# Stick-breaking attention: running total split into two float32r parts for the suffix matmuls

A Trainium2 kernel in raw Bass, reviewed for correctness before it was run.

## The reference

~~~python
import math
import jax, jax.numpy as jnp
from jax import lax
import numpy as np
D_MODEL = 1024
BATCH = 1
SEQ = 1024
DEPTH = 1
CHUNK = 64
Q_BLOCK = 128
SB_HEADS = 8
SB_HEAD_DIM = 64
SB_WIDTH = SB_HEADS * SB_HEAD_DIM
CA_HEADS = 8
CA_HEAD_DIM = 64
CA_WIDTH = CA_HEADS * CA_HEAD_DIM
CA_LEFT_CHUNKS = 8
CA_BAND = (CA_LEFT_CHUNKS + 1) * CHUNK
CA_PAD = CA_LEFT_CHUNKS * CHUNK
REL_CLIP = 128
N_REL = 2 * REL_CLIP + 1
IN_COLS = 3 * SB_WIDTH + 3 * CA_WIDTH + 2 * D_MODEL
PEER_HEADS = 8
PEER_N_KEYS = 128
PEER_N_EXPERTS = PEER_N_KEYS * PEER_N_KEYS
PEER_QUERY_DIM = 256
PEER_HALF = PEER_QUERY_DIM // 2
PEER_TOPK = 16
PEER_TOKEN_BLOCK = 128
RMS_EPS = 1e-6
NEG_INF = -1e30
kernel_name = "hybrid_stickbreak_chunkattn_peer"
def rmsnorm(x, g):
    xf = x.astype(jnp.float32)
    y = xf * lax.rsqrt(jnp.mean(xf * xf, axis=-1, keepdims=True) + RMS_EPS)
    return (y * g.astype(jnp.float32)).astype(x.dtype)
def split_in_proj(p):
    widths = (SB_WIDTH,) * 3 + (CA_WIDTH,) * 3 + (D_MODEL, D_MODEL)
    cuts = np.cumsum(widths)[:-1].tolist()
    return jnp.split(p, cuts, axis=-1)
def stick_breaking_attention(q, k, v):
    B, S, H, Dh = q.shape
    scale = 1.0 / math.sqrt(Dh)
    kf = k.astype(jnp.float32)
    vf = v.astype(jnp.float32)
    key_pos = jnp.arange(S)
    def one_block(i):
        start = i * Q_BLOCK
        qb = lax.dynamic_slice_in_dim(q, start, Q_BLOCK, axis=1).astype(jnp.float32)
        z = jnp.einsum('bqhd,bkhd->bhqk', qb, kf) * scale
        qpos = start + jnp.arange(Q_BLOCK)
        causal = (key_pos[None, :] < qpos[:, None])[None, None]
        log_1m = jnp.where(causal, jax.nn.log_sigmoid(-z), 0.0)
        after = lax.cumsum(log_1m, axis=3, reverse=True) - log_1m
        w = jnp.where(causal, jnp.exp(jax.nn.log_sigmoid(z) + after), 0.0)
        return jnp.einsum('bhqk,bkhd->bqhd', w, vf)
    out = lax.map(one_block, jnp.arange(S // Q_BLOCK))
    return jnp.moveaxis(out, 0, 1).reshape(B, S, H, Dh)
def chunked_rel_attention(q, k, v, rel_table):
    B, S, H, Dh = q.shape
    scale = 1.0 / math.sqrt(Dh)
    kp = jnp.pad(k, ((0, 0), (CA_PAD, 0), (0, 0), (0, 0)))
    vp = jnp.pad(v, ((0, 0), (CA_PAD, 0), (0, 0), (0, 0)))
    rel = jnp.arange(CHUNK)[:, None] + CA_PAD - jnp.arange(CA_BAND)[None, :]
    bias = rel_table.astype(jnp.float32)[:, jnp.clip(rel, -REL_CLIP, REL_CLIP) + REL_CLIP]
    def one_chunk(c):
        start = c * CHUNK
        qc = lax.dynamic_slice_in_dim(q, start, CHUNK, axis=1).astype(jnp.float32)
        kb = lax.dynamic_slice_in_dim(kp, start, CA_BAND, axis=1).astype(jnp.float32)
        vb = lax.dynamic_slice_in_dim(vp, start, CA_BAND, axis=1).astype(jnp.float32)
        s = jnp.einsum('bqhd,bkhd->bhqk', qc, kb) * scale + bias[None]
        valid = (start - CA_PAD + jnp.arange(CA_BAND)) >= 0
        s = jnp.where(valid[None, None, None, :], s, NEG_INF)
        p = jax.nn.softmax(s, axis=-1)
        return jnp.einsum('bhqk,bkhd->bqhd', p, vb)
    out = lax.map(one_chunk, jnp.arange(S // CHUNK))
    return jnp.moveaxis(out, 0, 1).reshape(B, S, H, Dh)
def peer_ffn(h, w_query, sub_keys, expert_u, expert_v):
    B, S, D = h.shape
    tokens = h.reshape(B * S // PEER_TOKEN_BLOCK, PEER_TOKEN_BLOCK, D)
    keys_f = sub_keys.astype(jnp.float32)
    def one_block(xb):
        xf = xb.astype(jnp.float32)
        q = (xb @ w_query).astype(jnp.float32).reshape(PEER_TOKEN_BLOCK, PEER_HEADS, 2, PEER_HALF)
        scores = jnp.einsum('thpc,hpnc->thpn', q, keys_f)
        top_v, top_i = lax.top_k(scores, PEER_TOPK)
        cand_v = (top_v[:, :, 0, :, None] + top_v[:, :, 1, None, :]).reshape(
            PEER_TOKEN_BLOCK, PEER_HEADS, PEER_TOPK * PEER_TOPK)
        cand_i = (top_i[:, :, 0, :, None] * PEER_N_KEYS + top_i[:, :, 1, None, :]).reshape(
            PEER_TOKEN_BLOCK, PEER_HEADS, PEER_TOPK * PEER_TOPK)
        best_v, best_pos = lax.top_k(cand_v, PEER_TOPK)
        expert_idx = jnp.take_along_axis(cand_i, best_pos, axis=-1)
        g = jax.nn.softmax(best_v, axis=-1)
        u = expert_u[expert_idx].astype(jnp.float32)
        a = jax.nn.gelu(jnp.einsum('thkd,td->thk', u, xf), approximate=False)
        vsel = expert_v[expert_idx].astype(jnp.float32)
        return jnp.einsum('thk,thkd->td', g * a, vsel).astype(xb.dtype)
    out = lax.map(one_block, tokens)
    return out.reshape(B, S, D)
def setup_inputs(seed: int = 0) -> dict:
    key = jax.random.key(seed)
    ks = jax.random.split(key, 16)
    f32 = jnp.float32
    nrm = lambda k, shape, s: jax.random.normal(k, shape, f32) * s
    return {
        "x": nrm(ks[0], (BATCH, SEQ, D_MODEL), 1.0),
        "norm_mix": 1.0 + nrm(ks[1], (DEPTH, D_MODEL), 0.02),
        "w_in": nrm(ks[2], (DEPTH, D_MODEL, IN_COLS), D_MODEL ** -0.5),
        "w_sb_proj": nrm(ks[3], (DEPTH, SB_WIDTH, D_MODEL), SB_WIDTH ** -0.5),
        "w_ca_proj": nrm(ks[4], (DEPTH, CA_WIDTH, D_MODEL), CA_WIDTH ** -0.5),
        "ca_rel_bias": nrm(ks[5], (DEPTH, CA_HEADS, N_REL), 0.5),
        "w_out": nrm(ks[6], (DEPTH, D_MODEL, D_MODEL), D_MODEL ** -0.5),
        "norm_ffn": 1.0 + nrm(ks[7], (DEPTH, D_MODEL), 0.02),
        "peer_w_query": nrm(ks[8], (DEPTH, D_MODEL, PEER_HEADS * PEER_QUERY_DIM), D_MODEL ** -0.5),
        "peer_sub_keys": nrm(ks[9], (DEPTH, PEER_HEADS, 2, PEER_N_KEYS, PEER_HALF), PEER_HALF ** -0.5),
        "peer_u": nrm(ks[10], (DEPTH, PEER_N_EXPERTS, D_MODEL), D_MODEL ** -0.5),
        "peer_v": nrm(ks[11], (DEPTH, PEER_N_EXPERTS, D_MODEL), 0.5),
        "norm_final": 1.0 + nrm(ks[12], (D_MODEL,), 0.02),
    }
def reference(x, norm_mix, w_in, w_sb_proj, w_ca_proj, ca_rel_bias, w_out, norm_ffn,
              peer_w_query, peer_sub_keys, peer_u, peer_v, norm_final):
    B, S, _ = x.shape
    for layer in range(DEPTH):
        h = rmsnorm(x, norm_mix[layer])
        proj = h @ w_in[layer]
        q_sb, k_sb, v_sb, q_ca, k_ca, v_ca, gate_sb, gate_ca = split_in_proj(proj)
        sb4 = lambda t: t.reshape(B, S, SB_HEADS, SB_HEAD_DIM)
        ca4 = lambda t: t.reshape(B, S, CA_HEADS, CA_HEAD_DIM)
        o_sb = stick_breaking_attention(sb4(q_sb), sb4(k_sb), sb4(v_sb)).reshape(B, S, SB_WIDTH)
        o_ca = chunked_rel_attention(ca4(q_ca), ca4(k_ca), ca4(v_ca),
                                     ca_rel_bias[layer]).reshape(B, S, CA_WIDTH)
        br_sb = (o_sb.astype(x.dtype) @ w_sb_proj[layer]).astype(jnp.float32)
        br_ca = (o_ca.astype(x.dtype) @ w_ca_proj[layer]).astype(jnp.float32)
        merged = (jax.nn.sigmoid(gate_sb.astype(jnp.float32)) * br_sb
                  + jax.nn.sigmoid(gate_ca.astype(jnp.float32)) * br_ca)
        x = x + merged.astype(x.dtype) @ w_out[layer]
        h2 = rmsnorm(x, norm_ffn[layer])
        x = x + peer_ffn(h2, peer_w_query[layer], peer_sub_keys[layer],
                         peer_u[layer], peer_v[layer])
    return rmsnorm(x, norm_final)
_drawn_inputs = setup_inputs
def setup_inputs(seed=0):
    import zlib
    import numpy as np
    out = dict(_drawn_inputs(seed))
    spreads = {}
    factors = {}
    for name, (base, spread) in spreads.items():
        noise = np.random.default_rng([zlib.crc32(name.encode()), seed]).standard_normal(out[name].shape)
        drawn = base * np.exp(spread * noise) if base else spread * noise
        out[name] = __import__('jax').numpy.asarray(drawn.astype(out[name].dtype))
    for name, factor in factors.items():
        out[name] = (out[name] * factor).astype(out[name].dtype)
    return out
~~~

## The kernel before

This version passed the check below.

Parts that the change does not touch are left out, as marked.

~~~python
from contextlib import ExitStack
import concourse.bass as bass
from concourse import mybir
ALU = mybir.AluOpType
ACT = mybir.ActivationFunctionType
F32 = mybir.dt.float32
F32R = mybir.dt.float32r
I32 = mybir.dt.int32
U32 = mybir.dt.uint32
AX_X = mybir.AxisListType.X
P = 128
D = 1024
S = 1024
NB = S // P
NC = D // P
HD = 64
HEADS = 8
WIDTH = HEADS * HD
NCT = WIDTH // P
HALF = 512
EPS = 1e-6
MASKED = -1e30
CHUNK = 64
LOWEST = -3.0e38
BAND = 5 * P
REL = 128
NREL = 2 * REL + 1
EXT = BAND + P
PH = 8
NK = 128
NS = 2 * PH
TOPK = 16
NEXP = NK * NK
EXP_AND_LN = 6
NSEL = PH * TOPK
# ... lines 36 to 39 left out
def normalise_and_project(nc, x, norm_mix, w_in, rel_reversed, ident, h_hi, h_lo, qkT_dram, v_dram, ext_dram, bias_dram):
    XR = 4
    COLS = HALF // 2
    RAW = 3
    PER_ATT = 3 * WIDTH // COLS
    CHUNKS = 2 * PER_ATT
    UNITS = 4
    with ExitStack() as ctx:
        def sb(name, shape, dt=F32):
            return ctx.enter_context(nc.sbuf_tensor(name, shape, dt))
        def sem(name):
            return ctx.enter_context(nc.semaphore(name))
# ... lines 52 to 68 left out
        turned = ctx.enter_context(nc.psum_tensor("turned", [P, 2, NC, P], F32))
        acc = ctx.enter_context(nc.psum_tensor("proj_acc", [P, UNITS, HALF], F32))
# ... lines 71 to 93 left out
        def _(sp):
# ... lines 95 to 98 left out
            for j in range(XR):
                sp.dma_start(xt[:, j, :], x_rows[j]).then_inc(x_in[j], 16)
            sp.dma_start(g1[:, :], norm_mix[0].rearrange("(c p) -> p c", p=P), allow_slow_non_contiguous=True).then_inc(g1_in, 16)
            for k in range(2):
                load_w(k)
# ... lines 104 to 112 left out
            for head in range(HEADS):
                sp.dma_start(bias_dram[head], ext_dram[head:head + 1, :].to_broadcast([P, EXT])).then_inc(window_out, 16)
            sp.wait_ge(window_out, 16 * HEADS)
            sp.wait_ge(hidden_set, 1)
# ... lines 117 to 122 left out
        def _(pool):
            nc.gpsimd.memset(hidden[:, :, :], MASKED).then_inc(hidden_set, 1)
            for k in range(CHUNKS):
                a, n, part = k // PER_ATT, k % PER_ATT // 2, k % 2
# ... lines 127 to 179 left out
        def _(dve):
            nc.vector.memset(eps[:, :], EPS).then_inc(eps_set, 1)
            def rest_of_w(k):
                dve.wait_ge(w_hi_set, k + 1)
                nc.vector.tensor_tensor(w_lo[:, k % 2, :, :], w[:, k % RAW, :, :], w_hi[:, k % 2, :, :].bitcast(F32), ALU.subtract).then_inc(w_lo_set, 1)
            def scale_x(i):
                dve.wait_ge(rooted, i + 1)
# ... lines 187 to 191 left out
            def whole_h(b):
# ... lines 193 to 195 left out
                nc.vector.tensor_tensor(h[:, b % 2, :, :], turned[:, b % 2, :, :],
                                        g1[:, :].unsqueeze(2).to_broadcast([P, NC, P]), ALU.mult).then_inc(h_set, 1)
            def rest_of_h(b):
                tokens = slice(b * P, (b + 1) * P)
                dve.wait_ge(h_hi_set, b + 1)
                nc.vector.tensor_tensor(h_lo[:, :, tokens], h[:, b % 2, :, :], h_hi[:, :, tokens].bitcast(F32), ALU.subtract).then_inc(h_lo_set, 1)
            scale_x(0)
            dve.wait_ge(g1_in, 16)
# ... lines 204 to 219 left out
            dve.wait_ge(ext_set, 2)
            nc.vector.tensor_scalar(ext[:, 0:EXT - NREL], ext[:, 0:EXT - NREL], rel[:, 0:1], None, ALU.add).then_inc(ext_set, 1)
            for k in range(CHUNKS):
                for u in range(UNITS):
                    if u == 1 and 1 <= k < CHUNKS - 1:
                        rest_of_w(k + 1)
                    if not is_v(k):
                        dve.wait_ge(staged, k * UNITS + u + 1)
                        dve.wait_ge(rest_stored[u], 16 * rests(k))
                        nc.vector.scalar_tensor_tensor(stage_lo[:, u, :].bitcast(F32R), acc[:, u, :], scale(k), stage[:, u, :],
                                                       op0=ALU.mult, op1=ALU.subtract).then_inc(rest_staged, 1)
        @block.tensor
        def _(pe):
            def turn_x(b):
# ... lines 234 to 236 left out
                for c in range(NC):
                    mm = nc.tensor.transpose(turned[:, b % 2, c, :], xs[:, b % XR, c * P:(c + 1) * P], ident[:, :])
                mm.then_inc(x_turned, 1)
            def unit(k, u):
# ... lines 241 to 258 left out
                                              w_hi[:, slot, c, :], w_lo[:, slot, c, :], c == 0, c == NC - 1)
                mm.then_inc(acc_full, 1)
            for b in range(NB):
                turn_x(b)
            for k in range(CHUNKS):
                for u in range(UNITS):
                    unit(k, u)
def load_queries_and_keys(sp, qk, qk_in, qkT_dram, attention, i):
    for h in range(2):
        for n in range(2):
            sp.dma_start(qk[:, h, n, :, :].bitcast(F32),
                         qkT_dram[attention, n, :, bass.ds(i * P + h * HD, HD), :].rearrange("s c t -> c s t")).then_inc(qk_in[h], 16)
def stick_breaking(nc, qkT_dram, v_dram, neg_suffix_r, neg_ones, ident_r, masked_r, oT_dram, ca_qk, ca_qk_in):
    LARGE = 30.0
    SLOTS = 6
    PARTS = 3
    WSLOTS = 3
    AHEAD = 4
    STEPS = [(t, j, max(0, j - 4 * t) * P) for t in range(2) for j in range(4 * t + 3, -1, -1)]
    NSTEP = 2 * len(STEPS)
    step = [(h, *STEPS[i]) for i in range(len(STEPS)) for h in range(2)]
    LAST = [n for n, (h, t, j, c0) in enumerate(step) if j == 0]
    with ExitStack() as ctx:
        def sb(name, shape, dt=F32):
            return ctx.enter_context(nc.sbuf_tensor(name, shape, dt))
        def sem(name):
            return ctx.enter_context(nc.semaphore(name))
        qk = sb("sb_qk", [HD, 2, 2, 2, S], F32R)
        v = sb("sb_v", [P, 2, NB, HD])
        low = sb("sb_low", [P, SLOTS, HALF])
        soft = sb("sb_soft", [P, SLOTS, HALF])
        soft_hi = sb("sb_soft_hi", [P, PARTS, HALF], F32R)
        soft_lo = sb("sb_soft_lo", [P, PARTS, HALF], F32R)
        wts = sb("sb_wts", [P, WSLOTS, HALF])
        total = sb("sb_total", [P, 2, HALF])
        out = sb("sb_out", [HD, 2, HALF])
        zeros = sb("sb_zeros", [P, P])
        z = ctx.enter_context(nc.psum_tensor("sb_z", [P, SLOTS, HALF], F32))
        o = ctx.enter_context(nc.psum_tensor("sb_o", [HD, 2, HALF], F32))
        qk_in = [sem("sb_qk_in0"), sem("sb_qk_in1")]
        v_in = [sem("sb_v_in0"), sem("sb_v_in1")]
        passed = sem("sb_passed")
        z_set, low_set, exp_set, log_set = sem("sb_z_set"), sem("sb_low_set"), sem("sb_exp"), sem("sb_log")
        soft_set, total_set, after_set = sem("sb_soft"), sem("sb_total"), sem("sb_after")
        hi_set, lo_set = sem("sb_soft_hi_set"), sem("sb_soft_lo_set")
        wts_set, wts_used, o_copied = sem("sb_wts"), sem("sb_wts_used"), sem("sb_copied")
        o_stored = [sem("sb_stored0"), sem("sb_stored1")]
        zeros_set = sem("sb_zeros_set")
        PAIRS = HEADS // 2
        block = ctx.enter_context(nc.Block())
        @block.sync
        def _(sp):
            def turn(i):
                sp.wait_ge(z_set, NSTEP * i)
                load_queries_and_keys(sp, qk, qk_in, qkT_dram, 0, i)
                for h in range(2):
                    sp.wait_ge(wts_used, NSTEP * i)
                    sp.sem_inc(passed, 1)
                    sp.dma_start(v[:, h, :, :], v_dram[0, :, bass.ds(i * P + h * HD, HD)].rearrange("(b p) d -> p b d", p=P)).then_inc(v_in[h], 16)
            turn(0)
            load_queries_and_keys(sp, ca_qk, ca_qk_in, qkT_dram, 1, 0)
            with sp.Fori(1, PAIRS) as i:
                turn(i)
        @block.gpsimd
        def _(pool):
            nc.gpsimd.memset(zeros[:, :], 0.0).then_inc(zeros_set, 1)
            pool.wait_ge(zeros_set, 1)
            def turn(i):
                for n, (h, t, j, c0) in enumerate(step):
                    first = j == 4 * t + 3
                    if j > 0:
                        old = HALF if first else max(0, j + 1 - 4 * t) * P
                        pool.wait_ge(soft_set, NSTEP * i + n + 1)
                        pool.wait_ge(after_set, NSTEP * i + n + 1)
                        s = soft[:, n % SLOTS, :]
                        if old < HALF:
                            last = nc.gpsimd.tensor_tensor(total[:, h, old:], total[:, h, old:], s[:, old:], ALU.add)
                        if old > c0:
                            last = nc.gpsimd.tensor_tensor(total[:, h, c0:old], s[:, c0:old], zeros[:, :], ALU.add)
                        last.then_inc(total_set, 1)
                    if j == 0:
                        k = LAST.index(n)
                        pool.wait_ge(o_copied, 4 * i + k + 1)
                        pool.dma_start(oT_dram[0, bass.ds(i * P + h * HD, HD), t * HALF:(t + 1) * HALF],
                                       out[:, k % 2, :]).then_inc(o_stored[k % 2], 16)
            turn(0)
            with pool.Fori(1, PAIRS) as i:
                turn(i)
            for k in range(2):
                pool.wait_ge(o_stored[k], 16 * 2 * PAIRS)
        def adds_before(n):
            return sum(1 for (h, t, j, c0) in step[:n] if j > 0)
        TOTALS = adds_before(NSTEP)
        @block.tensor
        def _(pe):
            def scores(i, n):
                h, t, j, c0 = step[n]
                if n < 2:
                    pe.wait_ge(qk_in[h], 32 * i + 32)
                pe.wait_ge(wts_set, NSTEP * i + n - SLOTS + 1 if n >= SLOTS else NSTEP * i)
                diag = j >= 4 * t
                keys, queries = slice(j * P, (j + 1) * P), slice(t * HALF + c0, (t + 1) * HALF)
                mm = split_matmul(nc, z[:, n % SLOTS, c0:], qk[:, h, 1, 0, keys], qk[:, h, 1, 1, keys],
                                  qk[:, h, 0, 0, queries], qk[:, h, 0, 1, queries], True, True)
                if diag:
                    mm = nc.tensor.matmul(z[:, n % SLOTS, c0:c0 + P], ident_r[:, :], masked_r[:, :], start=False, stop=True,
                                          skip_group_check=True)
                mm.then_inc(z_set, 1)
            def after(i, n):
                h, t, j, c0 = step[n]
                pe.wait_ge(lo_set, NSTEP * i + n + 1)
                for part in (soft_hi, soft_lo):
                    mm = nc.tensor.matmul(z[:, n % SLOTS, c0:], neg_suffix_r[:, :], part[:, n % PARTS, c0:],
                                          start=False, stop=True, skip_group_check=True)
                if j < 4 * t + 3:
                    old = max(0, j + 1 - 4 * t) * P
                    pe.wait_ge(total_set, TOTALS * i + adds_before(n - 1))
                    mm = nc.tensor.matmul(z[:, n % SLOTS, old:], neg_ones[:, :], total[:, h, old:],
                                          start=False, stop=True, skip_group_check=True)
                mm.then_inc(after_set, 1)
            def values(i, n):
                h, t, j, c0 = step[n]
                pe.wait_ge(wts_set, NSTEP * i + n + 1)
                if j == 4 * t + 3:
                    pe.wait_ge(o_copied, 4 * i + (h + 1 if t else 0))
                    pe.wait_ge(v_in[h], 16 * i + 16)
                mm = nc.tensor.matmul(o[:, h, c0:], v[:, h, j, :], wts[:, n % WSLOTS, c0:],
                                      start=(j == 4 * t + 3), stop=(j == 0), skip_group_check=True)
                mm.then_inc(wts_used, 1)
            def turn(i):
                for n in range(AHEAD):
# ... lines 390 to 402 left out
        def _(act):
            def log_part(i, n):
                h, t, j, c0 = step[n]
                act.wait_ge(low_set, NSTEP * i + n + 1)
                s = low[:, n % SLOTS, c0:]
                nc.scalar.activation(s, s, ACT.Exp).then_inc(exp_set, 1)
                act.wait_ge(exp_set, NSTEP * i + n + 1)
                nc.scalar.activation(s, s, ACT.Ln, bias=1.0).then_inc(log_set, 1)
            def weights(i, n):
                h, t, j, c0 = step[n]
                act.wait_ge(after_set, NSTEP * i + n + 1)
                if n >= WSLOTS:
                    act.wait_ge(wts_used, NSTEP * i + n - WSLOTS + 1)
                nc.scalar.activation(wts[:, n % WSLOTS, c0:], z[:, n % SLOTS, c0:], ACT.Exp).then_inc(wts_set, 1)
            act.add_instruction(mybir.InstLoadActFuncSet(name=nc.get_next_instruction_name(), act_func_set_id=EXP_AND_LN))
            def hi_part(i, n):
                h, t, j, c0 = step[n]
                act.wait_ge(soft_set, NSTEP * i + n + 1)
                if n >= PARTS:
                    act.wait_ge(after_set, NSTEP * i + n - PARTS + 1)
                nc.scalar.activation(soft_hi[:, n % PARTS, c0:], soft[:, n % SLOTS, c0:], ACT.Copy).then_inc(hi_set, 1)
            def turn(i):
                for n in range(3):
# ... lines 426 to 438 left out
        def _(dve):
            def limit(i, n):
                h, t, j, c0 = step[n]
                dve.wait_ge(z_set, NSTEP * i + n + 1)
                nc.vector.tensor_single_scalar(low[:, n % SLOTS, c0:], z[:, n % SLOTS, c0:], LARGE, ALU.min).then_inc(low_set, 1)
            def softplus(i, n):
                h, t, j, c0 = step[n]
                dve.wait_ge(log_set, NSTEP * i + n + 1)
                if n >= SLOTS:
                    dve.wait_ge(total_set, TOTALS * i + adds_before(n - SLOTS + 1))
                nc.vector.tensor_tensor(soft[:, n % SLOTS, c0:], z[:, n % SLOTS, c0:], low[:, n % SLOTS, c0:], ALU.max).then_inc(soft_set, 1)
            def lo_part(i, n):
                h, t, j, c0 = step[n]
                dve.wait_ge(hi_set, NSTEP * i + n + 1)
                nc.vector.tensor_tensor(soft_lo[:, n % PARTS, c0:], soft[:, n % SLOTS, c0:], soft_hi[:, n % PARTS, c0:].bitcast(F32), ALU.subtract).then_inc(lo_set, 1)
            def copy_out(i, k):
                n = LAST[k]
                h, t, j, c0 = step[n]
                dve.wait_ge(wts_used, NSTEP * i + n + 1)
                dve.wait_ge(o_stored[k % 2], 32 * i + 16 * (k // 2))
                nc.vector.tensor_copy(out[:, k % 2, :], o[:, h, :]).then_inc(o_copied, 1)
            def turn(i):
                for n in range(AHEAD):
                    limit(i, n)
                softplus(i, 0)
                softplus(i, 1)
                lo_part(i, 0)
                for n in range(NSTEP):
                    if n + 2 < NSTEP:
                        softplus(i, n + 2)
                    if n + AHEAD < NSTEP:
                        limit(i, n + AHEAD)
                    if n + 1 < NSTEP:
                        lo_part(i, n + 1)
                    if n - 2 in LAST:
                        copy_out(i, LAST.index(n - 2))
                for k, n in enumerate(LAST):
                    if n + 2 >= NSTEP:
                        copy_out(i, k)
            turn(0)
            with dve.Fori(1, PAIRS) as i:
                turn(i)
def load_gate_weights(sp, wg, wg_in, w_in, i):
    for a in range(2):
        sp.dma_start(wg[:, a, :, :], w_in[0].rearrange("(c p) n -> p c n", p=P)[:, :, bass.ds(i * P + (6 * WIDTH + a * D), P)]).then_inc(wg_in, 16)
def chunk_attention(nc, qkT_dram, v_dram, ident, bias_dram, oT_dram, qk, qk_in, w_in, wg, wg_in):
    SLOTS = 2
    ROWS = 8
    LAG = 4
    step = [(h, qb, min(qb, 4) + 1) for qb in range(NB) for h in range(2)]
    NSTEP = len(step)
    PAIRS = HEADS // 2
    with ExitStack() as ctx:
        def sb(name, shape, dt=F32):
            return ctx.enter_context(nc.sbuf_tensor(name, shape, dt))
        def sem(name):
            return ctx.enter_context(nc.semaphore(name))
# ... lines 496 to 503 left out
        s = ctx.enter_context(nc.psum_tensor("ca_s", [P, SLOTS, 2, HALF], F32))
        turned = ctx.enter_context(nc.psum_tensor("ca_turned", [P, 2 * HALF], F32))
        o = ctx.enter_context(nc.psum_tensor("ca_o", [HD, 2, HALF], F32))
# ... lines 507 to 514 left out
        def parts(nk):
            return [(0, BAND // 2), (BAND // 2, BAND)] if nk == 5 else [(0, nk * P)]
        @block.sync
        def _(sp):
            def turn(i):
                sp.wait_ge(s_set, NSTEP * i)
                if not isinstance(i, int):
                    load_queries_and_keys(sp, qk, qk_in, qkT_dram, 1, i)
                for h in range(2):
                    sp.wait_ge(biased_set, NSTEP * i)
# ... lines 525 to 527 left out
                for h in range(2):
                    sp.wait_ge(o_set, NSTEP * i)
                    sp.sem_inc(passed, 1)
                    sp.dma_start(v[:, h, :, :], v_dram[1, :, bass.ds(i * P + h * HD, HD)].rearrange("(b p) d -> p b d", p=P)).then_inc(v_in[h], 16)
            turn(0)
            load_gate_weights(sp, wg, wg_in, w_in, 0)
# ... lines 534 to 536 left out
        def _(pool):
# ... lines 538 to 541 left out
            def turn(i):
                for n in range(NSTEP):
                    h, qb, nk = step[n]
                    pool.wait_ge(inv_set, NSTEP * i + n + 1)
                    row = prob[:, n % ROWS, 0:nk * P]
                    nc.gpsimd.tensor_tensor(row, row, inv[:, n % ROWS:n % ROWS + 1].to_broadcast([P, nk * P]), ALU.mult).then_inc(prob_set, 1)
                    if n in (12, 13):
                        send(i, 0, n - 12)
# ... lines 550 to 617 left out
        def _(dve):
            def biased(i, n):
# ... lines 620 to 626 left out
                nc.vector.tensor_tensor(row.rearrange("p (a n) -> p a n", **split), s[:, n % SLOTS, 0:split["a"], 0:parts(nk)[0][1]],
                                        bias[:, h, BAND - nk * P:].rearrange("p (a n) -> p a n", **split), ALU.add).then_inc(biased_set, 1)
                dve.wait_ge(biased_set, NSTEP * i + n + 1)
                nc.vector.tensor_reduce(neg_top[:, n % ROWS:n % ROWS + 1], row, AX_X, ALU.max, negate=True).then_inc(neg_set, 1)
            def scaled(i, n):
                h, qb, nk = step[n]
# ... lines 633 to 653 left out
def gate_and_merge(nc, w_in, w_sb_proj, w_ca_proj, h_hi, h_lo, oT_dram, mT_dram, wg, wg_in):
    with ExitStack() as ctx:
        def sb(name, shape, dt=F32):
            return ctx.enter_context(nc.sbuf_tensor(name, shape, dt))
        def sem(name):
            return ctx.enter_context(nc.semaphore(name))
# ... lines 660 to 668 left out
        acc = ctx.enter_context(nc.psum_tensor("merge_acc", [P, 2, 4, HALF], F32))
# ... lines 670 to 676 left out
        PAIRS = NC // 2
# ... lines 678 to 681 left out
        def _(sp):
# ... lines 683 to 686 left out
            for k in range(2 * NCT):
                if k >= 3:
                    sp.wait_ge(o_lo_set, k - 2)
                sp.dma_start(o_stage[k % 3].rearrange("p a n -> p (a n)"), oT_dram[k // NCT, k % NCT * P:(k % NCT + 1) * P, :]).then_inc(o_in[k % 3], 16)
            with sp.Fori(1, NC) as i:
                sp.wait_ge(w_lo_set, 2 * i)
# ... lines 693 to 762 left out
        def _(dve):
            def rest_of_w(i, j):
                dve.wait_ge(w_hi_set, 4 * i + 2 * j + 1)
                nc.vector.tensor_tensor(wg_lo[:, j, :, :, :], wg[:, :, :, :], wg_hi[:, j, :, :, :].bitcast(F32), ALU.subtract).then_inc(w_lo_set, 1)
                dve.wait_ge(w_hi_set, 4 * i + 2 * j + 2)
                nc.vector.tensor_tensor(wp_lo[:, j, :, :, :], wp[:, :, :, :], wp_hi[:, j, :, :, :].bitcast(F32), ALU.subtract).then_inc(w_lo_set, 1)
            def turn(i, last):
                for n in range(4):
# ... lines 771 to 779 left out
                    dve.wait_ge(stored[u], 16 * (2 * i + n // 2))
                    nc.vector.tensor_tensor(merged[:, u, :], gate[:, u, 0, :], gate[:, u, 1, :], ALU.add).then_inc(merged_set, 1)
            rest_of_w(0, 0)
            for k in range(2 * NCT):
                o_hi = oT_hi[:, k // NCT, k % NCT, :].bitcast(F32)
                dve.wait_ge(o_hi_set, k + 1)
                nc.vector.tensor_tensor(oT_lo[:, k // NCT, k % NCT, :], o_stage[k % 3].rearrange("p a n -> p (a n)"), o_hi, ALU.subtract).then_inc(o_lo_set, 1)
            rest_of_w(0, 1)
            turn(0, False)
# ... lines 789 to 791 left out
def route_and_retrieve(nc, x, w_out, norm_ffn, w_query, keysT, expert_u, expert_v, norm_final, ident, mT_dram, out):
    RU = 4
    RV = 4
    SLOTS = NSEL
    QG = NS * NK // HALF
    GH = PH // QG
    GL = NS // QG
    GE = GH * TOPK
    with ExitStack() as ctx:
        def sb(name, shape, dt=F32):
            return ctx.enter_context(nc.sbuf_tensor(name, shape, dt))
        def sem(name):
            return ctx.enter_context(nc.semaphore(name))
# ... lines 805 to 842 left out
        front = ctx.enter_context(nc.psum_tensor("front", [P, 4, HALF], F32))
        sums = ctx.enter_context(nc.psum_tensor("sums", [P, 2, HALF], F32))
# ... lines 845 to 911 left out
        def search_x1(b, u):
            nc.vector.wait_ge(unit_full, 16 * b + u + 1)
            nc.vector.wait_ge(x_in, 16 * b + 16)
            cols = slice(u * HALF, (u + 1) * HALF)
            nc.vector.tensor_tensor(x1n[:, cols], front[:, u, :], x1n[:, cols], ALU.add).then_inc(x1_set, 1)
        def search_h2(b):
            nc.vector.wait_ge(root_set, b + 1)
# ... lines 919 to 921 left out
        LISTS, SUMS, PICK = 5 * GL, 5 * GL + 1, 5 * GL + 1 + 5 * GH
        NSEARCH = PICK + 10
        PIECES = 20
        def search_piece(b, g, piece):
# ... lines 926 to 948 left out
            elif piece == 5:
                after_step(LISTS)
                first = tv[:, lists, :][:, 0::2, :].unsqueeze(3).to_broadcast([P, GH, TOPK, TOPK])
                second = tv[:, lists, :][:, 1::2, :].unsqueeze(2).to_broadcast([P, GH, TOPK, TOPK])
                nc.vector.tensor_tensor(cand[:, heads, :].rearrange("p h (i j) -> p h i j", j=TOPK), first, second, ALU.add).then_inc(search, 1)
            elif piece < 11:
                rnd = piece - 6
# ... lines 956 to 968 left out
            elif piece == 11:
# ... lines 970 to 972 left out
                nc.vector.tensor_single_scalar(bij[:, 1, experts], flat, TOPK - 1, ALU.bitwise_and).then_inc(search, 1)
                nc.vector.tensor_tensor(shifted[:, heads, :], bv[:, heads, :], bv[:, heads, 0:1].to_broadcast([P, GH, TOPK]), ALU.subtract).then_inc(shift_set, 1)
            elif piece < 18:
                side, part = (piece - 12) // 3, (piece - 12) % 3
                after_step(PICK + 2 + piece - 12)
                rows = hot[:, experts, :]
                if part == 0:
                    pos = bij[:, side, experts].unsqueeze(2).to_broadcast([P, GE, TOPK])
                    nc.vector.tensor_tensor(rows, pos, iota[:, :].unsqueeze(1).to_broadcast([P, GE, TOPK]), ALU.is_equal).then_inc(search, 1)
                elif part == 1:
                    rows4 = rows.rearrange("p (h k) i -> p h k i", h=GH)
                    key = ti[:, lists, :][:, side::2, :].unsqueeze(2).to_broadcast([P, GH, TOPK, TOPK])
                    nc.vector.tensor_tensor(rows4, rows4, key, ALU.mult).then_inc(search, 1)
                else:
                    nc.vector.tensor_reduce(eij[:, side, experts], rows, AX_X, ALU.add).then_inc(search, 1)
            elif piece == 18:
                after_step(PICK + 8)
                nc.vector.wait_ge(idx_moved, QG * (b - 1) + g + 1 if not isinstance(b, int) or b else 0)
                nc.vector.scalar_tensor_tensor(idx_n[:, experts], eij[:, 0, experts], float(NK), eij[:, 1, experts],
                                               op0=ALU.mult, op1=ALU.add).then_inc(idx_set, 1)
                nc.vector.wait_ge(gexp_set, QG * b + g + 1)
                nc.vector.tensor_reduce(mass[:, heads], shifted[:, heads, :], AX_X, ALU.add).then_inc(search, 1)
                after_step(PICK + 9)
                nc.vector.reciprocal(minv[:, heads], mass[:, heads]).then_inc(search, 1)
            else:
                after_step(PICK + 10)
                nc.vector.tensor_tensor(gate_n[:, experts].rearrange("p (h k) -> p h k", h=GH), shifted[:, heads, :],
                                        minv[:, heads].unsqueeze(2).to_broadcast([P, GH, TOPK]), ALU.mult).then_inc(gate_set, 1)
        def search_exp(b, g):
            heads = slice(GH * g, GH * g + GH)
            nc.scalar.wait_ge(shift_set, QG * b + g + 1)
            nc.scalar.activation(shifted[:, heads, :], shifted[:, heads, :], ACT.Exp).then_inc(gexp_set, 1)
        UNIT_AT = [4, 12, 20, 22, 24, 30, 32, 36, 42, 44, 48, 54, 56, 60, 66, 68]
        GROUP_AT = [34, 55, 76, 97]
# ... lines 1007 to 1035 left out
        def _(sp):
# ... lines 1037 to 1042 left out
            for a in range(2):
                sp.dma_start(wo[:, :, a * HALF:(a + 1) * HALF], w_out[0].rearrange("(c p) n -> p c n", p=P)[:, :, a * HALF:(a + 1) * HALF]).then_inc(wo_in[a], 16)
                if a == 0:
                    search_block(0)
            sp.dma_start(g2[:, :], norm_ffn.to_broadcast([P, D])).then_inc(g2_in, 16)
            for g in range(QG):
                sp.dma_start(wq[:, :, g * HALF:(g + 1) * HALF], wq_rows[:, :, g * HALF:(g + 1) * HALF]).then_inc(wq_in[g], 16)
            sp.dma_start(keys[:, :, :], keysT).then_inc(keys_in, 16)
            sp.dma_start(gf[:, :], norm_final.rearrange("(a d) -> a d", a=1).to_broadcast([P, D])).then_inc(gf_in, 16)
            with sp.Fori(1, NB) as b:
                search_block(b)
        @block.gpsimd
        def _(pool):
            nc.gpsimd.iota(iota[:, :], [[1, TOPK]], base=0, channel_multiplier=0,
                           allow_small_or_imprecise_dtypes=True).then_inc(iota_set, 1)
            def gather_u(index, col, n, b):
                if b is not None:
# ... lines 1060 to 1068 left out
            def retrieve(b, last):
                def move_indices(g):
# ... lines 1071 to 1077 left out
                    experts = slice(GE * g, GE * g + GE)
                    nc.gpsimd.tensor_copy(idx_c[:, experts], idx_n[:, experts]).then_inc(idx_moved, 1)
                    pool.wait_ge(idx_moved, QG * b + g + 1)
                    pool.sem_inc(pool_passed, 1)
# ... lines 1082 to 1121 left out
        def _(act):
# ... lines 1123 to 1140 left out
            def retrieve(b, last):
                for s in range(SLOTS):
                    if s % TOPK == 0:
                        act.wait_ge(wts_set, PH * b + s // TOPK + 1)
                    act.wait_ge(v_free, SLOTS * b + s + 1)
                    nc.scalar.activation(diag[:, s % RV, :], ident[:, :], ACT.Copy, scale=wts[:, s:s + 1]).then_inc(diag_set, 1)
                    if s % TOPK == TOPK - 1 and not (last and s == SLOTS - 1):
                        gelu(s // TOPK + 1, b)
# ... lines 1149 to 1161 left out
        def _(dve):
# ... lines 1163 to 1170 left out
            def dot(n, h2, b):
                row = u_rows[:, n % RU, :]
                dve.wait_ge(u_in[n % RU], 16 * (SLOTS // RU) * b + 16 * (n // RU + 1))
                nc.vector.tensor_tensor_reduce(row, row, h2, 1.0, 0.0, ALU.mult, ALU.add,
                                               dots[:, n % SLOTS:n % SLOTS + 1]).then_inc(dot_set, 1)
            def weigh(h, gate, b):
# ... lines 1177 to 1181 left out
            def retrieve(b, last):
# ... lines 1183 to 1185 left out
                for s in range(SLOTS):
# ... lines 1187 to 1198 left out
                    elif not last:
                        dot(n, h2n[:, :], b)
                    if isinstance(b, int) and b == 0:
                        late_dve(s)
                    if not last:
# ... lines 1204 to 1212 left out
                dve.wait_ge(v_free, SLOTS * b + SLOTS + RV)
                nc.vector.tensor_tensor(x1c[:, :], sums[:, :, :].rearrange("p a n -> p (a n)"), x1c[:, :], ALU.add).then_inc(y_set, 1)
                dve.wait_ge(yroot_set, b + 1)
                nc.vector.reciprocal(rstdy[:, :], rooty[:, :]).then_inc(yrstd_set, 1)
                dve.wait_ge(yrstd_set, b + 1)
                dve.wait_ge(gf_in, 16)
                nc.vector.scalar_tensor_tensor(x1c[:, :], x1c[:, :], rstdy[:, 0:1], gf[:, :], op0=ALU.mult, op1=ALU.mult).then_inc(yout_set, 1)
            for piece in range(PIECES):
                if piece < TOPK:
                    dot(piece, h2n[:, :], 0)
                search_piece(0, 1, piece)
            dve.wait_ge(gate_set, 1)
            weigh(0, gate_n, 0)
            retrieve(0, False)
            with dve.Fori(1, NB - 1) as b:
                retrieve(b, False)
            retrieve(NB - 1, True)
def constants(nc, ident, neg_suffix, neg_ones, masked, ident_r, neg_suffix_r, masked_r):
    with ExitStack() as ctx:
        filled = ctx.enter_context(nc.semaphore("filled"))
        rounded = ctx.enter_context(nc.semaphore("rounded"))
        block = ctx.enter_context(nc.Block())
        @block.gpsimd
        def _(pool):
            nc.gpsimd.memset(ident[:, :], 0.0).then_inc(filled, 1)
            nc.gpsimd.memset(neg_ones[:, :], -1.0).then_inc(filled, 1)
            nc.gpsimd.memset(neg_suffix[:, :], -1.0).then_inc(filled, 1)
            nc.gpsimd.memset(masked[:, :], MASKED).then_inc(filled, 1)
            pool.wait_ge(filled, 4)
            nc.gpsimd.affine_select(out=ident[:, :], in_=ident[:, :], compare_op=ALU.not_equal, fill=1.0,
                                    base=0, pattern=[[-1, P]], channel_multiplier=1).then_inc(filled, 1)
            nc.gpsimd.affine_select(out=neg_suffix[:, :], in_=neg_suffix[:, :], compare_op=ALU.is_ge, fill=0.0,
                                    base=0, pattern=[[-1, P]], channel_multiplier=1).then_inc(filled, 1)
            nc.gpsimd.affine_select(out=masked[:, :], in_=masked[:, :], compare_op=ALU.is_ge, fill=0.0,
                                    base=0, pattern=[[-1, P]], channel_multiplier=1).then_inc(filled, 1)
        @block.vector
        def _(dve):
            dve.wait_ge(filled, 7)
            nc.vector.tensor_copy(ident_r[:, :], ident[:, :]).then_inc(rounded, 1)
            nc.vector.tensor_copy(neg_suffix_r[:, :], neg_suffix[:, :]).then_inc(rounded, 1)
            nc.vector.tensor_copy(masked_r[:, :], masked[:, :]).then_inc(rounded, 1)
            dve.wait_ge(rounded, 3)
def program(nc, x, norm_mix, w_in, w_sb_proj, w_ca_proj, rel_reversed, w_out, norm_ffn, w_query, keysT,
            expert_u, expert_v, norm_final, out):
    def dram(name, shape):
        return nc.dram_tensor(name, shape, F32, kind="Internal").ap()
    qkT_dram = dram("qkT_dram", [2, 2, 2, WIDTH, S])
    v_dram = dram("v_dram", [2, S, WIDTH])
    oT_dram = dram("oT_dram", [2, WIDTH, S])
    mT_dram = dram("mT_dram", [D, S])
    ext_dram = dram("ext_dram", [HEADS, EXT])
    bias_dram = dram("bias_dram", [HEADS, P, EXT])
    with ExitStack() as ctx:
        ident, neg_suffix, neg_ones, masked = (ctx.enter_context(nc.sbuf_tensor(n, [P, P], F32))
                                               for n in ("ident", "neg_suffix", "neg_ones", "masked"))
        ident_r, neg_suffix_r, masked_r = (ctx.enter_context(nc.sbuf_tensor(n, [P, P], F32R))
                                           for n in ("ident_r", "neg_suffix_r", "masked_r"))
        constants(nc, ident, neg_suffix, neg_ones, masked, ident_r, neg_suffix_r, masked_r)
        ca_qk_in = [ctx.enter_context(nc.semaphore(f"ca_qk_in{h}")) for h in range(2)]
        wg_in = ctx.enter_context(nc.semaphore("gate_w_in"))
        with nc.sbuf_tensor("h_hi", [P, NC, S], F32R) as h_hi, nc.sbuf_tensor("h_lo", [P, NC, S], F32R) as h_lo:
            normalise_and_project(nc, x, norm_mix, w_in, rel_reversed, ident, h_hi, h_lo, qkT_dram, v_dram, ext_dram, bias_dram)
            with nc.sbuf_tensor("w_gate", [P, 2, NC, P], F32) as wg:
                with nc.sbuf_tensor("ca_qk", [HD, 2, 2, 2, S], F32R) as ca_qk:
                    stick_breaking(nc, qkT_dram, v_dram, neg_suffix_r, neg_ones, ident_r, masked_r, oT_dram, ca_qk, ca_qk_in)
                    chunk_attention(nc, qkT_dram, v_dram, ident, bias_dram, oT_dram, ca_qk, ca_qk_in, w_in, wg, wg_in)
                gate_and_merge(nc, w_in, w_sb_proj, w_ca_proj, h_hi, h_lo, oT_dram, mT_dram, wg, wg_in)
        route_and_retrieve(nc, x, w_out, norm_ffn, w_query, keysT, expert_u, expert_v, norm_final, ident, mT_dram, out)
_INS = ["x", "norm_mix", "w_in", "w_sb_proj", "w_ca_proj", "ca_rel_bias", "w_out", "norm_ffn", "peer_w_query",
        "peer_sub_keys", "peer_u", "peer_v", "norm_final"]
def kernel(**inputs):
    import numpy as np
    import concourse.bacc as bacc
    from concourse.bass_utils import run_bass_kernel_spmd
    nc = bacc.Bacc("TRN2", target_bir_lowering=False, num_devices=1)
    arrays, args = {}, []
    for name in _INS:
# ... lines 1290 to 1296 left out
        args.append(nc.dram_tensor(f"in_{name}", a.shape, mybir.dt.from_np(a.dtype), kind="ExternalInput").ap())
    args.append(nc.dram_tensor("out_y", (1, S, D), F32, kind="ExternalOutput").ap())
    program(nc, *args)
    return run_bass_kernel_spmd(nc, [arrays], core_ids=[0]).results[0]["out_y"]
~~~

## The change

The carried sum of softplus values, `total`, was fed to the tensor engine as a plain fp32 operand against `neg_ones`. The new version splits it as `soft` is already split. GpSimd writes a float32r copy `total_hi`, VectorE writes the remainder `total_lo`, and two float32r matmuls against `neg_ones_r` replace the single fp32 one. Two new semaphores order the parts, and the remainder is computed one step behind the main VectorE loop so that it is ready for the step two later that uses the same head.

~~~diff
--- before.py
+++ after.py
@@ -267,9 +267,9 @@
     for h in range(2):
         for n in range(2):
             sp.dma_start(qk[:, h, n, :, :].bitcast(F32),
                          qkT_dram[attention, n, :, bass.ds(i * P + h * HD, HD), :].rearrange("s c t -> c s t")).then_inc(qk_in[h], 16)
-def stick_breaking(nc, qkT_dram, v_dram, neg_suffix_r, neg_ones, ident_r, masked_r, oT_dram, ca_qk, ca_qk_in):
+def stick_breaking(nc, qkT_dram, v_dram, neg_suffix_r, neg_ones_r, ident_r, masked_r, oT_dram, ca_qk, ca_qk_in):
     LARGE = 30.0
     SLOTS = 6
     PARTS = 3
     WSLOTS = 3
@@ -290,8 +290,10 @@
         soft_hi = sb("sb_soft_hi", [P, PARTS, HALF], F32R)
         soft_lo = sb("sb_soft_lo", [P, PARTS, HALF], F32R)
         wts = sb("sb_wts", [P, WSLOTS, HALF])
         total = sb("sb_total", [P, 2, HALF])
+        total_hi = sb("sb_total_hi", [P, 2, HALF], F32R)
+        total_lo = sb("sb_total_lo", [P, 2, HALF], F32R)
         out = sb("sb_out", [HD, 2, HALF])
         zeros = sb("sb_zeros", [P, P])
         z = ctx.enter_context(nc.psum_tensor("sb_z", [P, SLOTS, HALF], F32))
         o = ctx.enter_context(nc.psum_tensor("sb_o", [HD, 2, HALF], F32))
@@ -300,13 +302,17 @@
         passed = sem("sb_passed")
         z_set, low_set, exp_set, log_set = sem("sb_z_set"), sem("sb_low_set"), sem("sb_exp"), sem("sb_log")
         soft_set, total_set, after_set = sem("sb_soft"), sem("sb_total"), sem("sb_after")
         hi_set, lo_set = sem("sb_soft_hi_set"), sem("sb_soft_lo_set")
+        total_hi_set, total_lo_set = sem("sb_total_hi_set"), sem("sb_total_lo_set")
         wts_set, wts_used, o_copied = sem("sb_wts"), sem("sb_wts_used"), sem("sb_copied")
         o_stored = [sem("sb_stored0"), sem("sb_stored1")]
         zeros_set = sem("sb_zeros_set")
         PAIRS = HEADS // 2
         block = ctx.enter_context(nc.Block())
+        def adds_before(n):
+            return sum(1 for (h, t, j, c0) in step[:n] if j > 0)
+        TOTALS = adds_before(NSTEP)
         @block.sync
         def _(sp):
             def turn(i):
                 sp.wait_ge(z_set, NSTEP * i)
@@ -335,8 +341,10 @@
                             last = nc.gpsimd.tensor_tensor(total[:, h, old:], total[:, h, old:], s[:, old:], ALU.add)
                         if old > c0:
                             last = nc.gpsimd.tensor_tensor(total[:, h, c0:old], s[:, c0:old], zeros[:, :], ALU.add)
                         last.then_inc(total_set, 1)
+                        pool.wait_ge(total_set, TOTALS * i + adds_before(n + 1))
+                        nc.gpsimd.tensor_tensor(total_hi[:, h, c0:], total[:, h, c0:], zeros[:, 0:1].to_broadcast([P, HALF - c0]), ALU.add).then_inc(total_hi_set, 1)
                     if j == 0:
                         k = LAST.index(n)
                         pool.wait_ge(o_copied, 4 * i + k + 1)
                         pool.dma_start(oT_dram[0, bass.ds(i * P + h * HD, HD), t * HALF:(t + 1) * HALF],
@@ -345,11 +353,8 @@
             with pool.Fori(1, PAIRS) as i:
                 turn(i)
             for k in range(2):
                 pool.wait_ge(o_stored[k], 16 * 2 * PAIRS)
-        def adds_before(n):
-            return sum(1 for (h, t, j, c0) in step[:n] if j > 0)
-        TOTALS = adds_before(NSTEP)
         @block.tensor
         def _(pe):
             def scores(i, n):
                 h, t, j, c0 = step[n]
@@ -371,11 +376,12 @@
                     mm = nc.tensor.matmul(z[:, n % SLOTS, c0:], neg_suffix_r[:, :], part[:, n % PARTS, c0:],
                                           start=False, stop=True, skip_group_check=True)
                 if j < 4 * t + 3:
                     old = max(0, j + 1 - 4 * t) * P
-                    pe.wait_ge(total_set, TOTALS * i + adds_before(n - 1))
-                    mm = nc.tensor.matmul(z[:, n % SLOTS, old:], neg_ones[:, :], total[:, h, old:],
-                                          start=False, stop=True, skip_group_check=True)
+                    pe.wait_ge(total_lo_set, TOTALS * i + adds_before(n - 1))
+                    for part in (total_hi, total_lo):
+                        mm = nc.tensor.matmul(z[:, n % SLOTS, old:], neg_ones_r[:, :], part[:, h, old:],
+                                              start=False, stop=True, skip_group_check=True)
                 mm.then_inc(after_set, 1)
             def values(i, n):
                 h, t, j, c0 = step[n]
                 pe.wait_ge(wts_set, NSTEP * i + n + 1)
@@ -450,8 +456,12 @@
             def lo_part(i, n):
                 h, t, j, c0 = step[n]
                 dve.wait_ge(hi_set, NSTEP * i + n + 1)
                 nc.vector.tensor_tensor(soft_lo[:, n % PARTS, c0:], soft[:, n % SLOTS, c0:], soft_hi[:, n % PARTS, c0:].bitcast(F32), ALU.subtract).then_inc(lo_set, 1)
+            def lo_total(i, n):
+                h, t, j, c0 = step[n]
+                dve.wait_ge(total_hi_set, TOTALS * i + adds_before(n + 1))
+                nc.vector.tensor_tensor(total_lo[:, h, c0:], total[:, h, c0:], total_hi[:, h, c0:].bitcast(F32), ALU.subtract).then_inc(total_lo_set, 1)
             def copy_out(i, k):
                 n = LAST[k]
                 h, t, j, c0 = step[n]
                 dve.wait_ge(wts_used, NSTEP * i + n + 1)
@@ -469,8 +479,10 @@
                     if n + AHEAD < NSTEP:
                         limit(i, n + AHEAD)
                     if n + 1 < NSTEP:
                         lo_part(i, n + 1)
+                    if n >= 1 and step[n - 1][2] > 0:
+                        lo_total(i, n - 1)
                     if n - 2 in LAST:
                         copy_out(i, LAST.index(n - 2))
                 for k, n in enumerate(LAST):
                     if n + 2 >= NSTEP:
@@ -1226,9 +1238,9 @@
             retrieve(0, False)
             with dve.Fori(1, NB - 1) as b:
                 retrieve(b, False)
             retrieve(NB - 1, True)
-def constants(nc, ident, neg_suffix, neg_ones, masked, ident_r, neg_suffix_r, masked_r):
+def constants(nc, ident, neg_suffix, neg_ones, masked, ident_r, neg_suffix_r, neg_ones_r, masked_r):
     with ExitStack() as ctx:
         filled = ctx.enter_context(nc.semaphore("filled"))
         rounded = ctx.enter_context(nc.semaphore("rounded"))
         block = ctx.enter_context(nc.Block())
@@ -1250,9 +1262,10 @@
             dve.wait_ge(filled, 7)
             nc.vector.tensor_copy(ident_r[:, :], ident[:, :]).then_inc(rounded, 1)
             nc.vector.tensor_copy(neg_suffix_r[:, :], neg_suffix[:, :]).then_inc(rounded, 1)
             nc.vector.tensor_copy(masked_r[:, :], masked[:, :]).then_inc(rounded, 1)
-            dve.wait_ge(rounded, 3)
+            nc.vector.tensor_copy(neg_ones_r[:, :], neg_ones[:, :]).then_inc(rounded, 1)
+            dve.wait_ge(rounded, 4)
 def program(nc, x, norm_mix, w_in, w_sb_proj, w_ca_proj, rel_reversed, w_out, norm_ffn, w_query, keysT,
             expert_u, expert_v, norm_final, out):
     def dram(name, shape):
         return nc.dram_tensor(name, shape, F32, kind="Internal").ap()
@@ -1264,18 +1277,18 @@
     bias_dram = dram("bias_dram", [HEADS, P, EXT])
     with ExitStack() as ctx:
         ident, neg_suffix, neg_ones, masked = (ctx.enter_context(nc.sbuf_tensor(n, [P, P], F32))
                                                for n in ("ident", "neg_suffix", "neg_ones", "masked"))
-        ident_r, neg_suffix_r, masked_r = (ctx.enter_context(nc.sbuf_tensor(n, [P, P], F32R))
-                                           for n in ("ident_r", "neg_suffix_r", "masked_r"))
-        constants(nc, ident, neg_suffix, neg_ones, masked, ident_r, neg_suffix_r, masked_r)
+        ident_r, neg_suffix_r, neg_ones_r, masked_r = (ctx.enter_context(nc.sbuf_tensor(n, [P, P], F32R))
+                                           for n in ("ident_r", "neg_suffix_r", "neg_ones_r", "masked_r"))
+        constants(nc, ident, neg_suffix, neg_ones, masked, ident_r, neg_suffix_r, neg_ones_r, masked_r)
         ca_qk_in = [ctx.enter_context(nc.semaphore(f"ca_qk_in{h}")) for h in range(2)]
         wg_in = ctx.enter_context(nc.semaphore("gate_w_in"))
         with nc.sbuf_tensor("h_hi", [P, NC, S], F32R) as h_hi, nc.sbuf_tensor("h_lo", [P, NC, S], F32R) as h_lo:
             normalise_and_project(nc, x, norm_mix, w_in, rel_reversed, ident, h_hi, h_lo, qkT_dram, v_dram, ext_dram, bias_dram)
             with nc.sbuf_tensor("w_gate", [P, 2, NC, P], F32) as wg:
                 with nc.sbuf_tensor("ca_qk", [HD, 2, 2, 2, S], F32R) as ca_qk:
-                    stick_breaking(nc, qkT_dram, v_dram, neg_suffix_r, neg_ones, ident_r, masked_r, oT_dram, ca_qk, ca_qk_in)
+                    stick_breaking(nc, qkT_dram, v_dram, neg_suffix_r, neg_ones_r, ident_r, masked_r, oT_dram, ca_qk, ca_qk_in)
                     chunk_attention(nc, qkT_dram, v_dram, ident, bias_dram, oT_dram, ca_qk, ca_qk_in, w_in, wg, wg_in)
                 gate_and_merge(nc, w_in, w_sb_proj, w_ca_proj, h_hi, h_lo, oT_dram, mT_dram, wg, wg_in)
         route_and_retrieve(nc, x, w_out, norm_ffn, w_query, keysT, expert_u, expert_v, norm_final, ident, mT_dram, out)
 _INS = ["x", "norm_mix", "w_in", "w_sb_proj", "w_ca_proj", "ca_rel_bias", "w_out", "norm_ffn", "peer_w_query",
~~~

## The check

The check is the build for the chip, then a run in the instruction-level simulator with its race detector on. The run must end, and the outputs must be finite and agree with the reference within bounds. The ways it can end:

A. it passes
B. a data race: two accesses to the same memory (SBUF, PSUM or DRAM) that nothing orders, a PSUM bank conflict among them
C. a semaphore race: a wait that different increments can meet, or an increment or clear that is not ordered with a wait and can change what the wait sees
D. deadlock or hang: instructions wait on each other for ever, whether the build finds the cycle, the simulator stops, or the run times out
E. NaN or inf turns up in an output or on the way
F. wrong values: finite, but they differ from the reference by more than the check allows
G. a read of memory that was never written or still holds another tile's data, or an access out of bounds
H. the build refuses the kernel: no space, an operand or instruction that the hardware rules do not allow, or a check of the builder such as low-precision accumulation
I. the chip stops the program with an error

## The review, before the run

**Step table.** `STEPS` runs j=3..0 for t=0 and j=7..0 for t=1, with two heads each, so `NSTEP` = 24. Steps 6 and 7 have j=0 at t=0. Steps 8 and 9 are (t=1, j=7). `LAST` = [6, 7, 22, 23]. `adds_before(8)` = 6, `adds_before(9)` = 7 and `TOTALS` = 20.

**Reuse of `total`, `total_hi` and `total_lo`.**
- For step n+2, Pool waits `after_set` ≥ n+3 before it writes `total` and then `total_hi`. So `after(n+2)` has finished reading the old parts.
- `after(n+2)` itself waits `total_lo_set` ≥ `adds_before(n+1)`, which covers `lo_total(n)`. The VectorE read of `total` is therefore over before Pool overwrites it.
- `lo_total(n+2)` waits on `total_hi_set`, which follows the same Pool wait, so overwriting `total_lo` is safe too.
- At the change of t, `after(6)` requires the remainder of step 4, and Pool's step 8 waits for `after_set` ≥ 9. This is safe.

**Read after write on Pool.** The `total_hi` copy waits for `total_set` to reach `adds_before(n + 1)`. That wait covers both preceding adds, because `last` carries the increment.

**PE waits only on `total_lo_set`.** VectorE waited on `total_hi_set` before that increment, so both parts are ordered transitively. `soft_hi` and `soft_lo` already use this pattern.

**Columns.** Step n writes `c0:`. Step n+2 reads `old:` with its own j one lower, so `old` equals the earlier `c0`. No unwritten column is read.

**Space.** The tensors live during stick-breaking add up to about 202.5 KiB per partition: h parts 64, two qk tensors 64, gate weights 8, the stage's own buffers 62.5 and constants 4. The Trainium skill's page on SBUF gives about 208 KiB usable. The extra 512 bytes of `neg_ones_r` also stay live in later stages whose allocations are not fully visible.

**Dtypes and numerics.** Both matmul operands are float32r. `neg_ones_r` is copied in `constants`, and the final wait rises to 4. Hi plus lo is the same scheme as for `soft`.

**Waits around the j=0 steps.** This place deserves the least trust. The change makes VectorE wait on Pool's next total, while Pool already waits on VectorE's output copies. Follow turn 0.

- Pool, steps 0 to 5: six increments of `total_hi_set`.
- Pool, step 6: `pool.wait_ge(o_copied, 4 * i + k + 1)` with k=0 needs 1.
- Pool, step 7: the same line with k=1 needs 2. Pool cannot begin step 8 before this wait is met.
- VectorE, iteration 8: `step[7]` has j=0, so there is no `lo_total`. `copy_out(0, 0)` runs and `o_copied` becomes 1.
- VectorE, iteration 9: `softplus(11)` needs `total_set` ≥ 6, which holds. `limit(13)` and `lo_part(10)` run.
- Next in iteration 9, `if n >= 1 and step[n - 1][2] > 0` is true, since `step[8]` has j=7. `lo_total(0, 8)` waits for `total_hi_set` ≥ `adds_before(9)` = 7.
- `copy_out(0, 1)`, the only source of the second `o_copied` increment, stands after that call in the same iteration.

So VectorE waits for the seventh `total_hi_set`, which Pool issues only in step 8. Pool stands in step 7 waiting for the second `o_copied`, which VectorE issues only after `lo_total(0, 8)`. Both queues run in order and no other instruction raises either semaphore.

PE then stops at `after(0, 10)`, which needs `total_lo_set` ≥ 7 while it stands at 6. The old code had no such cycle. There VectorE's only wait on Pool totals was the slot-reuse wait in `softplus`, and PE waited on `total_set` directly.

This happens on the first turn and does not depend on timing. Calling `copy_out` before `lo_total` in the iteration would break this cycle.

**Other steps.** During steps 0 to 5 each `lo_total(n-1)` needs only Pool work whose own inputs are already issued, so the kernel does reach step 7.

Chances: A 3%, B 2%, C 1%, D 90%, E 0.5%, F 1%, G 0.5%, H 1.5%, I 0.5%.

Forecast: D

## The result

The version deadlocked.

~~~text
DeadlockException: Deadlock detected!
simulate(): machine quiescent with 10 timeline(s) still parked — deadlock:
  core 0 I-17434: parked on SemWait { wait: SyncWait { sync_type: semaphore, id: 145, ant_name: Some("sb_z_set"), wait_mode: sem_ge_reg, wait_value: None, wait_reg: Some("SP_tmp_2535") }, receive_overhead_ns: 0 }
  core 0 I-2615: parked on SemWait { wait: SyncWait { sync_type: semaphore, id: 158, ant_name: Some("sb_copied"), wait_mode: sem_ge_imm, wait_value: Some(2), wait_reg: None }, receive_overhead_ns: 8 }
  core 0 I-3088: parked on DeviceAcquire { device: Engine { engine: PE, component: WAIT_STAGE }, role: OTHER, parts: DeviceParts { mask: 65535, mode: 0 } }
  core 0 I-3088: parked on SemWait { wait: SyncWait { sync_type: semaphore, id: 155, ant_name: Some("sb_total_lo_set"), wait_mode: sem_ge_imm, wait_value: Some(7), wait_reg: None }, receive_overhead_ns: 29 }
  core 0 I-3089: parked on DeviceAcquire { device: Engine { engine: PE, component: WAIT_STAGE }, role: OTHER, parts: DeviceParts { mask: 65535, mode: 0 } }
  core 0 I-3092: parked on DeviceAcquire { device: Engine { engine: PE, component: WAIT_STAGE }, role: OTHER, parts: DeviceParts { mask: 65535, mode: 0 } }
  core 0 I-3776: parked on SemWait { wait: SyncWait { sync_type: semaphore, id: 149, ant_name: Some("sb_soft"), wait_mode: sem_ge_imm, wait_value: Some(13), wait_reg: None }, receive_overhead_ns: 4 }
  core 0 I-4282: parked on SemWait { wait: SyncWait { sync_type: semaphore, id: 154, ant_name: Some("sb_total_hi_set"), wait_mode: sem_ge_imm, wait_value: Some(7), wait_reg: None }, receive_overhead_ns: 7 }
  core 0 I-4284: parked on DeviceAcquire { device: Engine { engine: DVE, component: WAIT_STAGE }, role: OTHER, parts: DeviceParts { mask: 65535, mode: 0 } }
  Core 0: PL waits for DVE, DVE waits for PL.
  The program has branches, so an instruction said to be still to come may never run.
  Core 0: PL is stuck at I-2615 (DMACopy, kernel.py:350): sb_copied (Sem158) is 1 and must be >= 2. DVE I-4285 (TensorCopy, kernel.py:469) would add 1, but comes 2 instructions after I-4282, where DVE is stuck; 6 more instructions would add to it.
  Core 0: DVE is stuck at I-4282 (TensorTensor, kernel.py:463): sb_total_hi_set (Sem154) is 6 and must be >= 7. PL I-2620 (TensorTensor, kernel.py:346) would add 1, but comes 3 instructions after I-2615, where PL is stuck; 33 more instructions would add to it.
[cut]
~~~

## The repair

A later version passed the same check. Against the failing version:

~~~diff
--- before.py
+++ after.py
@@ -323,38 +323,43 @@
                     sp.dma_start(v[:, h, :, :], v_dram[0, :, bass.ds(i * P + h * HD, HD)].rearrange("(b p) d -> p b d", p=P)).then_inc(v_in[h], 16)
             turn(0)
             load_queries_and_keys(sp, ca_qk, ca_qk_in, qkT_dram, 1, 0)
             with sp.Fori(1, PAIRS) as i:
                 turn(i)
         @block.gpsimd
         def _(pool):
             nc.gpsimd.memset(zeros[:, :], 0.0).then_inc(zeros_set, 1)
             pool.wait_ge(zeros_set, 1)
+            def send(i, k):
+                h, t, j, c0 = step[LAST[k]]
+                pool.wait_ge(o_copied, 4 * i + k + 1)
+                pool.dma_start(oT_dram[0, bass.ds(i * P + h * HD, HD), t * HALF:(t + 1) * HALF],
+                               out[:, k % 2, :]).then_inc(o_stored[k % 2], 16)
             def turn(i):
                 for n, (h, t, j, c0) in enumerate(step):
                     first = j == 4 * t + 3
                     if j > 0:
                         old = HALF if first else max(0, j + 1 - 4 * t) * P
                         pool.wait_ge(soft_set, NSTEP * i + n + 1)
                         pool.wait_ge(after_set, NSTEP * i + n + 1)
                         s = soft[:, n % SLOTS, :]
                         if old < HALF:
                             last = nc.gpsimd.tensor_tensor(total[:, h, old:], total[:, h, old:], s[:, old:], ALU.add)
                         if old > c0:
                             last = nc.gpsimd.tensor_tensor(total[:, h, c0:old], s[:, c0:old], zeros[:, :], ALU.add)
                         last.then_inc(total_set, 1)
                         pool.wait_ge(total_set, TOTALS * i + adds_before(n + 1))
                         nc.gpsimd.tensor_tensor(total_hi[:, h, c0:], total[:, h, c0:], zeros[:, 0:1].to_broadcast([P, HALF - c0]), ALU.add).then_inc(total_hi_set, 1)
-                    if j == 0:
-                        k = LAST.index(n)
-                        pool.wait_ge(o_copied, 4 * i + k + 1)
-                        pool.dma_start(oT_dram[0, bass.ds(i * P + h * HD, HD), t * HALF:(t + 1) * HALF],
-                                       out[:, k % 2, :]).then_inc(o_stored[k % 2], 16)
+                    if n - 3 in LAST:
+                        send(i, LAST.index(n - 3))
+                for k, n in enumerate(LAST):
+                    if n + 3 >= NSTEP:
+                        send(i, k)
             turn(0)
             with pool.Fori(1, PAIRS) as i:
                 turn(i)
             for k in range(2):
                 pool.wait_ge(o_stored[k], 16 * 2 * PAIRS)
         @block.tensor
         def _(pe):
             def scores(i, n):
                 h, t, j, c0 = step[n]
~~~

## Which parts matter

Each of these was run through the same check:

- only the part of the repair at lines 332 to 332 (from `def turn(i):`) of the failing version: deadlocked, as before

## Why

**The lines.** The change puts a new VectorE call ahead of the output copy in each iteration of `for n in range(NSTEP):`. The call is `lo_total(i, n - 1)`, under `if n >= 1 and step[n - 1][2] > 0:`. It waits with `dve.wait_ge(total_hi_set, TOTALS * i + adds_before(n + 1))`. Pool still held its old wait inside step n, under `if j == 0:`, namely `pool.wait_ge(o_copied, 4 * i + k + 1)`.

**Code order in turn 0.** `NSTEP` is 24, steps 6 and 7 have j=0 at t=0, and steps 8 and 9 have j=7 at t=1.

- Pool: steps 0 to 5 raise `total_hi_set` to 6. Step 6 waits for `o_copied` ≥ 1, and step 7 waits for `o_copied` ≥ 2. The seventh `total_hi_set` comes in step 8, after both waits.
- VectorE: iteration 8 makes no `lo_total` call, because step 7 has j=0. It runs `copy_out(0, 0)`, so `o_copied` becomes 1. Iteration 9 calls `lo_total(0, 8)`, which needs `total_hi_set` ≥ `adds_before(9)` = 7. `copy_out(0, 1)`, which would bring `o_copied` to 2, stands after it.

So Pool stands at step 7, ahead of the increment VectorE needs. VectorE stands in iteration 9, ahead of the increment Pool needs. Neither can pass. Pool's wait at step 6 is harmless, since iteration 8 meets it.

**The message.** It gives exactly these numbers: `sb_copied (Sem158) is 1 and must be >= 2` on PL and `sb_total_hi_set (Sem154) is 6 and must be >= 7` on DVE. It sums up: `PL waits for DVE, DVE waits for PL.`

The other parked waits follow from this cycle:
- `sb_total_lo_set` at 7 is `after(0, 10)` on PE, since `adds_before(9)` = 7.
- `sb_soft` at 13 is `hi_part(0, 12)` on ScalarE. `softplus(12)` belongs to VectorE's iteration 10, which is never reached.
- The SP wait on `sb_z_set` is held in a register, which fits the `Fori` loop; it needs all the scores of the turns before it.

The old version had no such cycle. There PE waited on `total_set`, and VectorE's only wait on Pool's totals was the slot-reuse wait in `softplus`, which at iteration 9 needs six. Its wait on `o_stored`, which Pool's stores raise, asks for 0 in `copy_out(0, 0)` and `copy_out(0, 1)`.

**The repair.** The `if j == 0:` block leaves the step, and the send now follows three steps later under `if n - 3 in LAST:`. Sends 0 and 1 therefore stand at the end of Pool's steps 9 and 10. By then Pool has issued `total_hi_set` increments 8 and 9. `lo_total(0, 8)` gets its 7, `copy_out(0, 1)` runs, and the later wait for `o_copied` ≥ 2 is met.

The tail loop `if n + 3 >= NSTEP:` sends the outputs of steps 22 and 23 after the last step.

This is a cure. The store still waits for `o_copied` and still raises `o_stored`, so no ordering was dropped.

Moving the DMA into `send` is only a rearrangement. The part run at line 332, which corresponds to adding that helper before `def turn(i):`, still deadlocked. What matters is where the call stands.

**Not settled.** The distance of three was not varied. By count, a delay of one step would already put send 1 after the seventh `total_hi_set` (not run). Calling `copy_out` before `lo_total` on VectorE also breaks the cycle by count (not run). It relies on PE issuing `values(0, 7)` before `after(0, 10)`. Those lines are left out, but the old version could not have passed otherwise.

## On a chip

It would hang on a chip as well: by the Trainium skill's page on PSUM the VectorE and GpSimdE queues are strict FIFO, so neither engine can reach the increment that stands behind its own unmet wait. The skill's page on debugging hangs lists unsatisfiable semaphore waits as a cause of kernel hangs. No chip run is shown.

## The review in hindsight

The review named the fault and the letter. The step that decided it was writing out the code order of both queues around the change from t=0 to t=1, with real counts: Pool's step 7 needs `o_copied` 2, VectorE's iteration 9 needs `total_hi_set` 7, and each increment stands behind the other engine's wait. The tool's values, 1 against 2 and 6 against 7, are the same. Its prediction that PE stops at `after(0, 10)` with `total_lo_set` at 6 also fits the parked wait for 7.

It also separated the harmless wait at step 6 from the fatal one at step 7 by noting that iteration 8 makes no `lo_total` call.

Its suggested cure, calling `copy_out` before `lo_total`, differs from the repair that was run and was not tried. The claim that it "would break this cycle" agrees with the counts. The review did not say that the claim also needs PE to have issued `values(0, 7)` by then; the old version's pass implies that.

## What to carry to other kernels

When a change makes engine A wait on engine B for the first time at some place in a loop, list every wait B already has on A and put both queues in code order. Count at the irregular trips, such as those that skip the common work and do an output copy instead, because the cycle here existed only there. A wait that guards a store that nothing needs soon, placed in the middle of a producer's loop, holds back everything behind it; here, moving it a few steps later, with a tail after the loop, kept the ordering and removed the cycle. After such a move, count again what waits for the store.
